# A change to a kernel

A Trainium2 kernel in raw Bass. Each change is traced through the code before it is run; then its result is given, and at the end why.

## The inputs

From the reference program:

~~~python
D_MODEL = 2048
BATCH = 1
SEQ = 256
DEPTH = 1
HEAD_DIM = 64
MIX_WIDTH = D_MODEL
SWA_WIDTH = 3 * MIX_WIDTH // 8
SWA_HEADS = SWA_WIDTH // HEAD_DIM
SWA_KV_HEADS = SWA_HEADS // 3
SWA_GROUP = SWA_HEADS // SWA_KV_HEADS
WINDOW = 128
SWA_BLOCK = 128
REL_BUCKETS = 32
REL_MAX_DIST = 128
GLA_WIDTH = 3 * MIX_WIDTH // 8
GLA_HEADS = 4
GLA_DV = GLA_WIDTH // GLA_HEADS
GLA_DK = GLA_DV // 2
GLA_LOWRANK = 16
GLA_CHUNK = 64
GATE_NORMALIZER = 16.0
GATE_LOG_MIN = -1.0
SB_WIDTH = MIX_WIDTH - SWA_WIDTH - GLA_WIDTH
SB_HEADS = SB_WIDTH // HEAD_DIM
SB_BLOCK = 128
D_FF = 4 * D_MODEL
RMS_EPS = 1e-6
NEG_INF = -1e30
PROJ_SIZES = (
    SWA_WIDTH, SWA_KV_HEADS * HEAD_DIM, SWA_KV_HEADS * HEAD_DIM,
    GLA_HEADS * GLA_DK, GLA_HEADS * GLA_DK, GLA_WIDTH, GLA_WIDTH, GLA_LOWRANK,
    SB_WIDTH, SB_WIDTH, SB_WIDTH,
)
PROJ_WIDTH = sum(PROJ_SIZES)
HEAD_DIM_2 = 128
N_Q_HEADS = 8
N_KV_HEADS = 2
GQA_GROUP = N_Q_HEADS // N_KV_HEADS
ATTN_WIDTH = N_Q_HEADS * HEAD_DIM_2
def setup_inputs(seed=0):
    out = dict(first_inputs(seed))
    for name, value in second_inputs(seed + 1).items():
        if name != "x":
            out[name + "_2"] = value
    return out
def setup_inputs(seed=0):
    import zlib
    import numpy as np
    out = dict(_drawn_inputs(seed))
    spreads = {}
    factors = {'swa_sinks': 4.109,
     'gla_gate_b': 4.218,
     'gla_norm': 3.739,
     'sb_out_norm': 2.838,
     'rel_bias_table_2': 8.0,
     'b_ada_2': 2.762,
     'pre_norm_g_2': 8.0,
     'post_norm_g_2': 8.0,
     'attn_sink_2': 8.0,
     'pool_scale_2': 8.0,
     'b_merge_2': 39.248,
     'swa_out_norm': 2.961}
    for name, (base, spread) in spreads.items():
        noise = np.random.default_rng([zlib.crc32(name.encode()), seed]).standard_normal(out[name].shape)
        drawn = base * np.exp(spread * noise) if base else spread * noise
        out[name] = __import__('jax').numpy.asarray(drawn.astype(out[name].dtype))
    for name, factor in factors.items():
        out[name] = (out[name] * factor).astype(out[name].dtype)
    return out
~~~

## The kernel

This version passes the check below. Parts that the changes do not touch are left out, as marked.

~~~python
import math
from contextlib import ExitStack
import numpy as np
import concourse.bass as bass
from concourse import mybir
from concourse.alu_op_type import AluOpType as ALU
P = 128
D_MODEL = 2048
TOK = 256
NT = TOK // P
KC = D_MODEL // P
NW = 512
D_FF = 4 * D_MODEL
EPS = 1e-6
NEG = -1e30
HD = 64
SWA_HEADS, SWA_KV, SWA_GROUP, SWA_W = 12, 4, 3, 768
GLA_HEADS, GLA_DK, GLA_DV, GLA_RANK, GLA_CHUNK = 4, 96, 192, 16, 64
SB_HEADS, SB_W = 8, 512
Q_HEADS2, KV_HEADS2, HD2 = 8, 2, 128
POOL_SIZES = (2, 4, 8, 16)
PGW = 256
PAD = max(POOL_SIZES) // 2
BUCKETS = 32
WINDOW = 128
TAB = 512
BUCKET_ROWS = BUCKETS + 1
RAW, SPLIT, AHEAD = 8, 4, 3
SUB = 2
WARM_UP = (2, 3, 4)
ADA_W = 3 * D_MODEL // 4
GRP = 32
FOLD = slice(32, 32 + GRP)
ADA_ROWS = 3 * D_MODEL // P
V_MIX, V_MLP, V_PRE, V_GAIN, V_C, V_POOL, V_FIN, V_MER, V_COLS = 0, 16, 32, 48, 64, 80, 88, 104, 136
C_ID, C_TRI, C_REV, C_SUFFIX, C_STRICT, C_NEG, C_ONES, C_CHUNK = range(8)
def constants():
    a, b = np.arange(P)[:, None], np.arange(P)[None, :]
    same = (a // GLA_CHUNK) == (b // GLA_CHUNK)
# ... lines 40 to 45 left out
    def buckets(n, exact, span):
        f = np.float32
        ratio = np.log(np.maximum(n, 1).astype(f) / f(exact)).astype(f) / f(math.log(WINDOW / exact))
        large = exact + (ratio * f(span - exact)).astype(np.int32)
        return np.where(n < exact, n, np.minimum(large, span - 1))
    dist = np.arange(TAB) - (TOK - 1)
    one = np.zeros((2, BUCKET_ROWS, TAB), np.float32)
    causal = np.where((dist >= 0) & (dist < WINDOW), buckets(np.maximum(dist, 0), BUCKETS // 2, BUCKETS), BUCKETS)
    half = BUCKETS // 2
    both = np.where(-dist > 0, half, 0) + buckets(np.abs(dist), half // 2, half)
    both = np.where(np.abs(dist) <= WINDOW, both, BUCKETS)
    one[0, causal, np.arange(TAB)] = 1.0
    one[1, both, np.arange(TAB)] = 1.0
    one = np.ascontiguousarray(one.transpose(1, 0, 2))
# ... lines 60 to 65 left out
SWA_END = SWA_W + 2 * SWA_KV * HD
BLR_AT = SWA_END + 2 * GLA_HEADS * GLA_DK + 2 * GLA_HEADS * GLA_DV
SB_AT = BLR_AT + GLA_RANK
TAIL_AT = SWA_END + 4 * NW
ALL = tuple(range(KC // SUB))
IN_COLS = [(0, NW), (NW, NW), (2 * NW, SWA_END - 2 * NW),
# ... lines 72 to 75 left out
O_BANK = [2, 3, 0, 1]
IN2_TURNED = [2, 4, 4, 4, 4, 4, 4, 4, 4]
def straight_subs():
    def block(w, col, n, pairs, lhs, bank, first=True, last=True, turned=0):
        return [(w, P * SUB * p, col, n, lhs, SUB * p, bank, first and k == 0, last and k == len(pairs) - 1, turned)
                for k, p in enumerate(pairs)]
    first = []
    for b, (col, n) in enumerate(IN_COLS):
# ... lines 84 to 92 left out
    for b, (col, n) in enumerate(IN2_COLS):
# ... lines 94 to 98 left out
STRAIGHT = straight_subs()
QUARTERS = 4
ADA_OPS = [0, 2, 4, 6, 7, 9, 11, 13, 14, 16, 18, 20, 21, 23, 25, 27, 28, 30, 32, 34, 35, 37, 39, 41, 42, 44, 46, 48,
           49, 51, 53, 55]
ADA_LOADS = [5 + 7 * _v // 2 for _v in range(16)]
MLP_SUBS, MERGE_SUBS = 8 * len(ALL), 3 * len(ALL)
PHASE = {}
# ... lines 106 to 111 left out
SUBS = _at
OUT_AT = 8 * len(IN_COLS)
HALVED = 28
STAGES = []
def stage(phase, slot, name, P=0, A=0, D=0, G=0):
    STAGES.append((phase, slot, name, dict(P=P, A=A, D=D, G=G)))
stage("P1", -1, "x_T0", P=2, A=2, D=2)
# ... lines 119 to 122 left out
stage("P1", 7, "in0", A=1)
stage("P1", 9, "vectors", D=1)
stage("P1", 15, "in1", A=1)
stage("P1", 16, "swa_T0", P=1, A=1, D=1)
stage("P1", 17, "swa_T1", P=1, A=1, D=1)
stage("P1", 23, "in2", A=1)
for _g, _s in enumerate((24, 30, 36)):
    stage("P1", _s, f"swa_L{_g}", P=1, D=4)
# ... lines 131 to 242 left out
    for phase, (_, _, turns) in PHASE.items():
# ... lines 244 to 255 left out
BASE, TURN, BY_SLOT = counts()
assert [s[:2] for s in STAGES] == sorted([s[:2] for s in STAGES]), "stages in the order of their slots"
def step(e, name, k, turn=None):
    phase, before_, steps = BASE[name]
    assert 0 <= k <= steps[e], (e, name, k)
    n = before_[e] + k
    return n if turn is None else turn * TURN[phase][e] + n
def done(e, name, turn=None):
    return step(e, name, BASE[name][2][e], turn)
def program(nc, t, out):
    f32, f32r = mybir.dt.float32, mybir.dt.float32r
    ACT = mybir.ActivationFunctionType
    AX = mybir.AxisListType
    ctx = ExitStack()
    with ctx:
        def sem(name):
            return ctx.enter_context(nc.semaphore(name))
        KB = 1024
        base = (nc.sbuf_base + 31) // 32 * 32
        room = nc.sbuf_usable_end - base
        ctx.enter_context(nc.sbuf_tensor("fence", [P, room // 4 - 16], f32))
        def put(name, at, shape, dt=f32):
            size = (4 * int(np.prod(shape[1:])) + 31) // 32 * 32
            assert at + size <= room - 64, (name, at, size, room)
            return nc.alloc_sbuf_tensor_at(name, shape, dt, offset=base + at), at + size
        raw, at = put("raw", 0, [P, RAW, SUB, NW])
        w_hi, at = put("w_hi", at, [P, SPLIT, SUB, NW], f32r)
        w_lo, at = put("w_lo", at, [P, SPLIT, SUB, NW], f32r)
        x, at = put("x_res", at, [P, NT, D_MODEL])
        X_AT = at
        x_pair, at = put("X_pair", at, [P, KC, 2, TOK], f32r)
        x_hi, x_lo = x_pair[:, :, 0, :], x_pair[:, :, 1, :]
        mats, at = put("mats", at, [P, 8, P])
        vecs, at = put("vecs_sb", at, [P, V_COLS])
        stat, at = put("stat", at, [P, 96])
        small, at = put("small", at, [P, 96])
        half, at = put("minus_half", at, [P, 8])
        cs, at = put("c_silu", at, [P, KC])
        ada_v, at = put("ada_v", at, [P, 2, KC])
        pre_g, at = put("pre_gain", at, [P, KC])
        sinks, at = put("sinks", at, [P, SWA_HEADS + Q_HEADS2])
        nsinks, at = put("nsinks", at, [P, SWA_HEADS + Q_HEADS2])
        AR = at
        Y_AT = (room - 64 - 32 * KB) // 32 * 32
        y_pair, _ = put("Y_pair", Y_AT, [P, KC, 2, TOK], f32r)
        y_hi, y_lo = y_pair[:, :, 0, :], y_pair[:, :, 1, :]
        swa, at = put("swa", AR, [P, NT, SWA_END])
        sbp, at = put("sbp", at, [P, NT, 3 * SB_W])
        gla, at = put("gla", at, [P, NT, SB_AT - SWA_END])
        M1_AT = at
        bias1, at = put("bias1", M1_AT, [P, SWA_HEADS, TOK])
        HT_AT = at
        heads_T, at = put("heads_T", HT_AT, [HD, 16, TOK])
        PR_AT = at
        probs, at = put("probs", PR_AT, [P, 1536])
        probs_T, at = put("probs_T", at, [P, 1536])
        soft, at = put("soft", at, [P, 1536])
        assert at <= room - 64, (at, room)
        onehot, _ = put("onehot_sb", PR_AT, [BUCKET_ROWS, 2, TAB])
        rel, _ = put("rel_sb", PR_AT + 4 * KB, [BUCKET_ROWS, SWA_HEADS + Q_HEADS2])
        tab, _ = put("tab_sb", PR_AT + 8 * KB, [SWA_HEADS, 2, TAB])
        GW = GLA_HEADS * GLA_DK
        GV = GLA_HEADS * GLA_DV
        lg, at = put("log_gate", M1_AT, [P, NT, GW])
        e_dec, at = put("e_dec", at, [P, NT, GW])
        e_inv, at = put("e_inv", at, [P, NT, GW])
        e_end, at = put("e_end", at, [P, NT, GW])
        assert at <= HT_AT
        qd_T, at = put("qd_T", HT_AT, [GLA_DK, NT, GLA_HEADS, P])
        ki_T, at = put("ki_T", at, [GLA_DK, NT, GLA_HEADS, P])
        sc_T, at = put("sc_T", at, [P, NT, GLA_HEADS, P])
        blr_T, at = put("blr_T", at, [GLA_RANK + 1, TOK])
        gw, at = put("gw_sb", at, [GLA_RANK + 1, GW])
        dec, at = put("decay", at, [GLA_DK, GLA_HEADS, 2 * NT])
        assert at <= PR_AT
        state, at = put("state", PR_AT, [GLA_DK, 3, GLA_HEADS, GLA_DV])
        k_inv, at = put("k_inv", PR_AT + 9 * KB, [P, NT, GW])
        ada_w, at = put("ada_w", AR, [P, 2, ADA_W])
        hid, at = put("hid", at, [P, NT, NW])
        x_nf, at = put("x_nf", at, [P, NT, NW])
        norm_f, at = put("norm_f", at, [P, D_MODEL])
        acc, at = put("ada_acc", at, [P, ADA_W])
        acc_T, at = put("ada_acc_T", at, [P, ADA_W])
        at = max(at, AR + 48 * KB)
        ada_sum, at = put("ada_sum", at, [P, QUARTERS * ADA_W // GRP])
        gate_T, _ = put("gate_T", at, [KC, P])
        b_ada, at = put("b_ada", at, [ADA_ROWS, P])
        post, at = put("post_gain", at, [KC, P])
        gate_v, at = put("gate_v", at, [P, KC])
        row, at = put("gate_row", at, [P, D_MODEL])
        assert at <= Y_AT, (at, Y_AT)
        y_n, _ = put("y_n", X_AT, [P, NT, D_MODEL])
        tmp_T, _ = put("tmp_T", X_AT + 16 * KB, [P, 4, NW])
        bias2, at2 = put("bias2", X_AT, [P, NT, Q_HEADS2, TOK])
        q2_T, at2 = put("q2_T", at2, [P, Q_HEADS2, TOK])
        k2_T, at2 = put("k2_T", at2, [P, KV_HEADS2, TOK])
        probs2, at2 = put("probs2", at2, [P, 4, TOK])
# ... lines 353 to 355 left out
        ya, at = put("ya", AR, [P, Q_HEADS2, TOK])
        v2, at = put("v2", at, [P, NT, KV_HEADS2 * P])
        probs2_T, at = put("probs2_T", AR + 12 * KB, [P, 4, 2, P])
        ga, at = put("ga", at, [P, 8, TOK])
        yp, _ = put("yp", at, [P, 8, TOK])
        u, at = put("u", at, [P, 8, PAD + TOK + PAD])
        gp, at = put("gp", at, [P, 8, TOK])
        sums, at = put("window_sums", at, [P, 2, 2, PAD + TOK + PAD])
        assert at <= AR + 48 * KB
        pool_edge, _ = put("pool_edge", AR + 10 * KB, [P, 4, 2, PAD])
        sig, at = put("sig", AR, [P, 2, 4, TOK])
        br, _ = put("br", at, [P, 4, TOK])
        m_hi, at = put("M_hi", AR + 16 * KB, [P, KC, TOK], f32r)
        m_lo, at = put("M_lo", at, [P, KC, TOK], f32r)
        o_sb, _ = put("o_sb", AR, [P, NT, D_MODEL])
        sq, _ = put("sq", X_AT, [P, NT, NW])
        G = ctx.enter_context(nc.psum_tensor("G", [P, 2, NT, NW], f32))
        S = ctx.enter_context(nc.psum_tensor("S", [P, 4, NW], f32))
        gate_row = nc.dram_tensor("gate_scratch", (KC, P), f32, kind="Internal").ap()
        scratch = nc.dram_tensor("bias_scratch", (SWA_HEADS + Q_HEADS2, TAB), f32, kind="Internal").ap()
        ident = mats[:, C_ID, :]
        OPER = {"X": (x_hi, x_lo), "Y": (y_hi, y_lo), "M": (m_hi, m_lo)}
        PAIR = {"X": x_pair, "Y": y_pair}
        def token_bank(bank, tt):
            return G[:, bank, tt, :] if bank < 2 else S[:, 2 * (bank - 2) + tt, :]
        S_BANKS = [S[:, k, :] for k in range(4)]
        G_BANKS = [G[:, k // 2, k % 2, :] for k in range(4)]
# ... lines 383 to 386 left out
        pe_side, act_side, dve_side, pool_side = (sem(n) for n in ("pe_side", "act_side", "dve_side", "pool_side"))
        SIDE = dict(P=pe_side, A=act_side, D=dve_side, G=pool_side)
# ... lines 389 to 399 left out
        def enter(eng, name, turn=None):
            phase, before_, _ = BASE[name]
            for e in "PADG":
                if before_[e]:
                    n = before_[e]
                    eng.wait_ge(SIDE[e], n if turn is None else turn * TURN[phase][e] + n)
# ... lines 406 to 429 left out
                                stages(name, i)
        def count(s, loop, k=0):
            return s + k if loop is None else loop[0] * loop[1] + s + k
        def x_chunks(name):
            k = int(name[-1])
            return list(range(4 * k, 4 * k + 4))
        def mix_chunks(name):
            return {"0": [0, 1, 2, 3, 4, 5, 12, 13], "1": [14, 15], "2": list(range(6, 12))}[name[-1]]
        def last_chunks(name):
            k = int(name[-1])
            return list(range(8)) if k == 0 else [2 * k + 6, 2 * k + 7]
        def chunked(tile):
            return tile[:, :, :].rearrange("p a (c q) -> p (a c) q", q=TOK)
        block = ctx.enter_context(nc.Block())
        def width(s):
            a0, n0, _ = PHASE["P1"]
            return STRAIGHT["P1"][s][3] if s < a0 + n0 else NW
        @block.sync
        def _(sp):
            def load(s, loop, w, row0, col, n):
                if s >= RAW:
                    sp.wait_ge(lo_ready, count(s, loop, 1 - RAW))
                k = s % RAW
                sp.dma_start(raw[:, k, :, 0:n], w[row0:row0 + P * SUB, col].rearrange("(c p) n -> p c n", p=P)
                             ).then_inc(raw_in[k], 16)
            def load_dyn(s, loop, w, row0, col):
                sp.wait_ge(lo_ready, count(s, loop, 1 - RAW))
                k = s % RAW
                sp.dma_start(raw[:, k, :, :], w[row0, col].rearrange("(c p) n -> p c n", p=P)
                             ).then_inc(raw_in[k], 16)
            def load_x(k):
                sp.dma_start(x[:, :, NW * k:NW * (k + 1)], t["x"][:, NW * k:NW * (k + 1)]
                             .rearrange("(t p) n -> p t n", p=P)).then_inc(x_in[k], 16)
            def straight(phase):
                at0 = PHASE[phase][0]
                for s, (w, row0, col, n, *_r) in enumerate(STRAIGHT[phase]):
                    if phase == "P1" and s in (1, 3, 5):
                        load_x((s + 1) // 2)
                    load(at0 + s, None, t[w], row0, slice(col, col + n), n)
# ... lines 469 to 505 left out
        def _(pe):
            def swap(out_, in_):
                return nc.tensor.transpose(out_, in_, ident)
# ... lines 509 to 540 left out
            def gemm_pair(s, loop, slot, lhs, c0, banks, first, last):
                pe.wait_ge(lo_ready, count(s, loop, 1))
                both = PAIR[lhs]
                for c in range(SUB):
                    for j, bank in enumerate(banks):
                        cut = slice(P * j, P * (j + 1))
                        nc.tensor.matmul(bank, w_hi[:, s % SPLIT, c, cut],
                                         both[:, c0 + c, :, :].rearrange("p a q -> p (a q)"),
                                         start=first and c == 0, stop=False, skip_group_check=True)
                        ins = nc.tensor.matmul(bank[:, 0:TOK], w_lo[:, s % SPLIT, c, cut], both[:, c0 + c, 0, :],
                                               start=False, stop=last and c == SUB - 1, skip_group_check=True)
                ins.then_inc(used, 1)
            def warm_up(n):
                for _ in range(n):
                    nc.tensor.matmul(S[:, 3, :], soft[:, 0:P], soft[:, 0:NW], start=True, stop=True)
            waits = {}
            def need(phase, s, e, value):
                waits.setdefault((phase, s), []).append((SIDE[e], value))
# ... lines 559 to 645 left out
            def fold(out_, c0, n):
                nc.tensor.matmul(out_, b_ada[:, :], mats[0:ADA_ROWS, C_ID, c0:c0 + n], start=True, stop=False,
                                 skip_group_check=True)
                sums = ada_sum[:, 4 * c0:4 * (c0 + n)].rearrange("p (c q) -> p q c", q=P // GRP)
                for q in range(P // GRP):
                    ins = nc.tensor.matmul(out_[GRP * q:GRP * (q + 1), :], mats[:, C_CHUNK, FOLD], sums[:, q, :],
                                           start=False, stop=True, skip_group_check=True)
                ins.then_inc(pe_side, 1)
            def cols(tile, at=0):
                return lambda c: (lambda tt: tile[:, tt, P * (c - at):P * (c - at + 1)])
            def stages(name, i):
# ... lines 657 to 685 left out
                    nc.tensor.matmul(S[0:SWA_HEADS, 0, :], rel[:, 0:SWA_HEADS], onehot[:, 0, :], start=True, stop=True)
                    nc.tensor.matmul(S[0:Q_HEADS2, 1, :], rel[:, SWA_HEADS:], onehot[:, 1, :],
                                     start=True, stop=True).then_inc(pe_side, 1)
                elif name[:5] in ("swa_T", "sb_T0", "sb_T1"):
                    src, h0 = (swa, 8 * int(name[-1])) if name[0:3] == "swa" else (sbp, 8 * int(name[-1]))
                    for h in range(8):
                        for tt in range(NT):
                            ins = swap(S[0:HD, h // 2, TOK * (h % 2) + P * tt:TOK * (h % 2) + P * (tt + 1)],
                                       src[:, tt, HD * (h0 + h):HD * (h0 + h + 1)])
                    ins.then_inc(pe_side, 1)
                elif name[:5] == "swa_L":
                    g = int(name[-1])
                    S3 = S[:, 0:3, :].rearrange("p a b -> p (a b)")
                    for k in range(6 if g < 2 else 12):
                        h = 6 * g + k if g < 2 else k
                        if g < 2:
                            ins = nc.tensor.matmul(S3[:, TOK * k:TOK * (k + 1)], heads_T[:, h, P:TOK],
                                                   heads_T[:, SWA_HEADS + h // SWA_GROUP, :], start=True, stop=True)
                        else:
                            ins = nc.tensor.matmul(S3[:, P * k:P * (k + 1)], heads_T[:, h, 0:P],
                                                   heads_T[:, SWA_HEADS + h // SWA_GROUP, 0:P], start=True, stop=True)
                    ins.then_inc(pe_side, 1)
                elif name[:5] == "swa_S":
                    for k in range(12):
# ... lines 710 to 724 left out
                                                   start=True, stop=True)
                    ins.then_inc(pe_side, 1)
                elif name[:4] == "sb_Z":
                    for k in range(4):
                        h = 4 * int(name[-1]) + k
                        nc.tensor.matmul(S[:, k // 2, TOK * (k % 2):TOK * (k % 2 + 1)], heads_T[:, SB_HEADS + h, 0:P],
                                         heads_T[:, h, :], start=True, stop=True)
                        ins = nc.tensor.matmul(S[:, 2, P * k:P * (k + 1)], heads_T[:, SB_HEADS + h, P:TOK],
                                               heads_T[:, h, P:TOK], start=True, stop=True)
                    ins.then_inc(pe_side, 1)
                elif name[:4] == "sb_S":
                    pe.wait_ge(const_in, 48)
# ... lines 737 to 743 left out
                                     start=True, stop=True).then_inc(pe_side, 1)
                elif name[:4] == "sb_V":
                    for k in range(4):
                        h = 4 * int(name[-1]) + k
                        v = 2 * SB_W + HD * h
                        w0 = probs_T[:, TOK * k:TOK * (k + 1)]
                        nc.tensor.matmul(S[:, 3, HD * k:HD * (k + 1)], w0[:, 0:P], sbp[:, 0, v:v + HD],
                                         start=True, stop=True)
                        o_ = S[:, 3, TOK + HD * k:TOK + HD * (k + 1)]
                        nc.tensor.matmul(o_, w0[:, P:TOK], sbp[:, 0, v:v + HD], start=True, stop=False)
                        ins = nc.tensor.matmul(o_, probs_T[:, 2 * NW + P * k:2 * NW + P * (k + 1)],
                                               sbp[:, 1, v:v + HD], start=False, stop=True)
# ... lines 756 to 851 left out
        def _(act):
            def main(s, loop, slot, *_r):
                k = s % RAW
                n = width(s)
                v = 16 * (s // RAW + 1)
                act.wait_ge(raw_in[k], v if loop is None else loop[0] * (16 * loop[1] // RAW) + v)
                if s >= SPLIT:
                    act.wait_ge(used, count(s, loop, 1 - SPLIT))
                nc.scalar.activation(w_hi[:, s % SPLIT, :, 0:n], raw[:, k, :, 0:n], ACT.Copy).then_inc(hi_ready, 1)
# ... lines 861 to 877 left out
            def mean_square(name, tile, n, col):
                flat = S[:, :, :].rearrange("p a b -> p (a b)")
                for tt in range(NT):
                    if tt:
                        act.wait_ge(act_side, step("A", name, tt))
                    nc.scalar.activation(flat[:, 0:n], tile(tt), ACT.Square, scale=n ** -0.5,
                                         accum_out=stat[:, col + tt:col + tt + 1]).then_inc(act_side, 1)
            def stages(name, i):
# ... lines 886 to 912 left out
                elif name == "bias_tab":
                    act.wait_ge(pe_side, done("P", name))
                    nc.scalar.activation(tab[:, 0, :], S[0:SWA_HEADS, 0, :], ACT.Copy)
                    nc.scalar.activation(tab[0:Q_HEADS2, 1, :], S[0:Q_HEADS2, 1, :], ACT.Copy).then_inc(act_side, 1)
                elif name[:3] == "inb":
                    b = int(name[3:])
# ... lines 919 to 933 left out
                elif name[:2] == "in":
# ... lines 935 to 937 left out
                    col, n = IN_COLS[b]
                    dst, a = (swa, 0) if col < SWA_END else (sbp, SB_AT) if col >= SB_AT else (gla, SWA_END)
                    for tt in range(NT):
                        ins = nc.scalar.activation(dst[:, tt, col - a:col - a + n], G[:, b % 2, tt, 0:n], ACT.Copy,
                                                   scale=stat[:, 2 + tt:3 + tt])
                    ins.then_inc(act_side, 1)
                elif name in ("swa_T0", "swa_T1", "sb_T0", "sb_T1"):
                    act.wait_ge(pe_side, done("P", name))
                    h0 = 8 * int(name[-1])
                    nc.scalar.activation(heads_T[:, h0:h0 + 4, :], S[0:HD, 0:2, :].rearrange("p a (h q) -> p (a h) q", h=2),
                                         ACT.Copy).then_inc(act_side, 1)
                elif name[:5] == "swa_E":
                    g = int(name[-1])
# ... lines 951 to 956 left out
                    act.wait_ge(dve_side, step("D", f"swa_L{g}", 4))
                    nc.scalar.activation(small[:, 48:48 + nh], small[:, 24:24 + nh], ACT.Exp).then_inc(act_side, 1)
                elif name[:5] == "swa_S":
                    act.wait_ge(pe_side, done("P", name))
                    nc.scalar.activation(probs_T[:, 0:1024], S[:, 0:2, :].rearrange("p a b -> p (a b)"),
                                         ACT.Copy).then_inc(act_side, 1)
                elif name == "swa_N":
                    mean_square(name, lambda tt: swa[:, tt, 0:SWA_W], SWA_W, 4)
                elif name == "sb_N":
                    mean_square(name, lambda tt: sbp[:, tt, 0:SB_W], SB_W, 8)
                elif name[:4] == "sb_Z":
                    act.wait_ge(pe_side, done("P", name))
                    nc.scalar.activation(probs[:, :], S[:, 0:3, :].rearrange("p a b -> p (a b)"), ACT.Copy,
                                         scale=HD ** -0.5).then_inc(act_side, 1)
                    nc.scalar.activation(probs_T[:, :], S[:, 0:3, :].rearrange("p a b -> p (a b)"), ACT.Abs,
                                         scale=HD ** -0.5).then_inc(act_side, 1)
                elif name[:4] == "sb_P":
                    nc.scalar.activation(probs_T[:, :], probs_T[:, :], ACT.Exp, scale=-1.0).then_inc(act_side, 1)
                    act.wait_ge(act_side, step("A", name, 1))
                    nc.scalar.activation(soft[:, :], probs_T[:, :], ACT.Ln, bias=1.0).then_inc(act_side, 1)
                elif name[:4] == "sb_W":
                    nc.scalar.activation(probs_T[:, :], probs[:, :], ACT.Exp).then_inc(act_side, 1)
                elif name == "gla_A":
                    act.wait_ge(pe_side, done("P", name))
                    nc.scalar.activation(blr_T[0:GLA_RANK, :], S[0:GLA_RANK, 0, 0:TOK], ACT.Copy).then_inc(act_side, 1)
                elif name == "gla_B":
                    act.wait_ge(pe_side, done("P", name))
                    nc.scalar.activation(e_dec[:, :, :], S[:, 1:3, 0:GW], ACT.Abs).then_inc(act_side, 1)
                    act.wait_ge(act_side, step("A", name, 1))
                    nc.scalar.activation(e_inv[:, :, :], e_dec[:, :, :], ACT.Exp, scale=-1.0).then_inc(act_side, 1)
                    act.wait_ge(act_side, step("A", name, 2))
                    nc.scalar.activation(e_end[:, :, :], e_inv[:, :, :], ACT.Ln, bias=1.0).then_inc(act_side, 1)
                elif name == "gla_C":
                    act.wait_ge(pe_side, done("P", name))
# ... lines 991 to 995 left out
                elif name == "gla_E":
                    act.wait_ge(pe_side, done("P", name))
                    nc.scalar.activation(qd_T[:, :, :, :], S[0:GLA_DK, 0:2, :].rearrange("p t (h q) -> p t h q", h=4),
                                         ACT.Copy).then_inc(act_side, 1)
                elif name == "gla_O":
                    act.wait_ge(pe_side, done("P", name))
# ... lines 1002 to 1090 left out
        def _(dve):
            def main(s, loop, slot, phase=None, i=None, local=None):
# ... lines 1093 to 1096 left out
                if phase == "P2" and local in ADA_OPS:
# ... lines 1098 to 1104 left out
                    else:
                        dve.wait_ge(ada_free, i * 32 + 2 * v + hf + 2)
                        nc.vector.scalar_tensor_tensor(a, w, cs[:, v:v + 1], a, ALU.mult, ALU.add).then_inc(ada_free, 1)
            def halves(name, hi, lo, chunks, i=None, gain=None):
                enter(dve, name, i)
                if name == "x_T0":
                    dve.wait_ge(vecs_in, 16)
                for k in range(len(chunks) // 2):
# ... lines 1113 to 1118 left out
                    else:
# ... lines 1120 to 1123 left out
                        ins.then_inc(dve_side, 1)
            def add_halves(dst, four):
                banks = four[:, :, :].rearrange("p b (h q) -> p b q h", h=2) if four is S else \
                    four[:, :, :, :].rearrange("p a b (h q) -> p (a b) q h", h=2)
                return nc.vector.tensor_reduce(dst, banks, axis=AX.X, op=ALU.add)
            def wide(ap, n):
                return ap.unsqueeze(2).broadcast_to([ap.shape[0], ap.shape[1], n])
            def softmax_max(name, score, bias, nh, sink0, scale):
                src, dst = score
                nc.vector.scalar_tensor_tensor(dst, src, scale, bias, ALU.mult, ALU.add).then_inc(dve_side, 1)
                dve.wait_ge(dve_side, step("D", name, 1))
                nc.vector.tensor_reduce(small[:, 0:nh], dst, axis=AX.X, op=ALU.max).then_inc(dve_side, 1)
                dve.wait_ge(dve_side, step("D", name, 2))
                nc.vector.scalar_tensor_tensor(small[:, 12:12 + nh], small[:, 0:nh], -1.0, nsinks[:, sink0:sink0 + nh],
                                               ALU.mult, ALU.min).then_inc(dve_side, 1)
                dve.wait_ge(dve_side, step("D", name, 3))
                nc.vector.tensor_tensor(small[:, 24:24 + nh], sinks[:, sink0:sink0 + nh], small[:, 12:12 + nh],
                                        ALU.add).then_inc(dve_side, 1)
            def softmax_sum(name, nh):
                first_step = 1 if name[:5] == "win_M" else 2
                nc.vector.tensor_tensor(small[:, 60:60 + nh], small[:, 36:36 + nh], small[:, 48:48 + nh],
                                        ALU.add).then_inc(dve_side, 1)
                dve.wait_ge(dve_side, step("D", name, first_step))
                nc.vector.reciprocal(small[:, 72:72 + nh], small[:, 60:60 + nh]).then_inc(dve_side, 1)
            def stages(name, i):
                if not BASE[name][2]["D"]:
# ... lines 1150 to 1157 left out
                if name == "mod":
                    dve.wait_ge(pe_side, done("P", name))
                    nc.vector.tensor_copy(ada_v[:, 0, :], G[:, 1, 0, 0:KC])
                    nc.vector.scalar_tensor_tensor(ada_v[:, 1, :], G[:, 1, 0, KC:2 * KC], 1.0, pre_g[:, :],
                                                   ALU.add, ALU.mult).then_inc(dve_side, 1)
                    return
                if name in ("h2_T0", "h2_scale"):
# ... lines 1165 to 1185 left out
                    dve.wait_ge(act_side, done("A", "down3", QUARTERS - 1))
                else:
                    enter(dve, name, i)
                if name in ("swa_T0", "swa_T1", "sb_T0", "sb_T1"):
                    dve.wait_ge(pe_side, done("P", name))
                    h0 = 8 * int(name[-1])
                    nc.vector.tensor_copy(heads_T[:, h0 + 4:h0 + 8, :], S[0:HD, 2:4, :].rearrange("p a (h q) -> p (a h) q", h=2)
                                          ).then_inc(dve_side, 1)
                elif name[:5] == "swa_L":
                    g = int(name[-1])
                    dve.wait_ge(pe_side, done("P", name))
                    if g == 0:
                        dve.wait_ge(bias1_in, 16)
                    S3 = S[:, 0:3, :].rearrange("p a b -> p (a b)")
                    if g < 2:
                        softmax_max(name, (S3.rearrange("p (h k) -> p h k", h=6), soft[:, :].rearrange("p (h k) -> p h k", h=6)),
                                    bias1[:, 6 * g:6 * g + 6, ::-1], 6, 6 * g, HD ** -0.5)
                    else:
                        softmax_max(name, (S3.rearrange("p (h k) -> p h k", h=12), soft[:, :].rearrange("p (h k) -> p h k", h=12)),
                                    bias1[:, :, P - 1::-1], 12, 0, HD ** -0.5)
                elif name[:5] == "swa_S":
                    dve.wait_ge(pe_side, done("P", name))
                    nc.vector.tensor_copy(probs_T[:, 1024:1536], S[:, 2, :]
                                          ).then_inc(dve_side, 1)
                    softmax_sum(name, 6 if int(name[-1]) < 2 else 12)
                elif name[:5] == "swa_V":
# ... lines 1212 to 1214 left out
                    nc.vector.tensor_tensor(swa[:, tt, HD * h0:HD * (h0 + nh)].rearrange("p (h d) -> p h d", d=HD),
                                            S[:, 2:4, :].rearrange("p a b -> p (a b)")[:, 0:HD * nh].rearrange("p (h d) -> p h d", d=HD),
                                            wide(small[:, 72:72 + nh], HD), ALU.mult).then_inc(dve_side, 1)
                elif name in ("swa_M", "sb_M"):
                    tile, n, c = (swa, SWA_W, 6) if name == "swa_M" else (sbp, SB_W, 10)
# ... lines 1220 to 1222 left out
                elif name[:4] == "sb_Q":
                    nc.vector.scalar_tensor_tensor(soft[:, :], probs[:, :], 0.0, soft[:, :], ALU.max, ALU.add).then_inc(dve_side, 1)
                    dve.wait_ge(dve_side, step("D", name, 1))
                    strict = mats[:, C_STRICT, :].unsqueeze(1).broadcast_to([P, 4, P])
# ... lines 1227 to 1230 left out
                elif name[:4] == "sb_S":
# ... lines 1232 to 1238 left out
                    nc.vector.tensor_tensor(a, a, neg, ALU.add)
                    nc.vector.tensor_tensor(b, b, neg, ALU.add).then_inc(dve_side, 1)
                elif name[:4] == "sb_V":
                    dve.wait_ge(pe_side, done("P", name))
# ... lines 1243 to 1327 left out
                elif name == "fin_stat":
                    nc.vector.tensor_reduce(stat[:, 80:84], stat[:, 64:80].rearrange("p (t n) -> p t n", t=4), axis=AX.X,
                                            op=ALU.add).then_inc(dve_side, 1)
                    dve.wait_ge(dve_side, step("D", name, 1))
                    nc.vector.tensor_scalar(stat[:, 84:86], stat[:, 80:82], EPS, None, ALU.add).then_inc(dve_side, 1)
                    dve.wait_ge(dve_side, step("D", name, 2))
                    nc.vector.scalar_tensor_tensor(stat[:, 86:88], stat[:, 84:86], EPS, stat[:, 82:84],
                                                   ALU.mult, ALU.add).then_inc(dve_side, 1)
                elif name[:5] == "x_fin":
                    tt = int(name[-1])
# ... lines 1338 to 1351 left out
                elif name[:5] == "win_L":
                    g = int(name[-1])
                    dve.wait_ge(pe_side, done("P", name))
                    if g == 0:
                        dve.wait_ge(bias2_in, 32)
                    h0 = 4 * (g // 2)
                    softmax_max(name, (S[:, 0:2, :].rearrange("p a (h k) -> p (a h) k", h=2), probs2[:, :, :]),
                                bias2[:, g % 2, h0:h0 + 4, ::-1], 4, SWA_HEADS + h0, HD2 ** -0.5)
                elif name[:5] == "win_S":
                    dve.wait_ge(pe_side, done("P", name))
                    nc.vector.tensor_copy(probs2_T[:, 2:4, :, :], S[:, 1, :].rearrange("p (h k q) -> p h k q", h=2, k=2)
# ... lines 1363 to 1374 left out
                elif name in ("pool_0", "pool_1", "pool_2", "pool_3"):
# ... lines 1376 to 1379 left out
                    for k in range(g + 1):
# ... lines 1381 to 1383 left out
                        nc.vector.tensor_tensor(sums[:, k % 2, :, lo:hi], from_[:, :, lo - back:hi - back],
                                                from_[:, :, lo + on:hi + on], ALU.add).then_inc(dve_side, 1)
                        dve.wait_ge(dve_side, step("D", name, k + 1))
                    total = sums[:, g % 2, :, PAD:PAD + TOK]
# ... lines 1388 to 1454 left out
            def one_over_rms(name, src, dst, n, k0=0):
                nc.gpsimd.tensor_scalar(stat[:, dst:dst + n], stat[:, src:src + n], EPS, None, ALU.add).then_inc(pool_side, 1)
                pool.wait_ge(pool_side, step("G", name, k0 + 1))
                nc.gpsimd.tensor_tensor(stat[:, dst:dst + n], stat[:, dst:dst + n], half[:, 0:n], ALU.pow).then_inc(pool_side, 1)
            def load(dst, src, arrived):
                pool.dma_start(dst, src).then_inc(arrived, 16)
            def skewed(at_, heads):
                ap = scratch[:, :]
                return bass.AP(tensor=ap.tensor, offset=at_, ap=[[1, P], [TAB, heads], [1, TOK]])
# ... lines 1464 to 1528 left out
WEIGHTS = ("w_in", "w_out", "w_mlp_in", "w_mlp_out", "w_ada_2", "w_in_2", "w_merge_2", "w_branch_attn_2",
           "w_branch_pool_2", "w_out_2", "w_pool_group_2", "gla_gate_w")
def kernel(**inputs):
# ... lines 1532 to 1534 left out
    def by_feature(v):
        return v.reshape(-1, P).T
# ... lines 1537 to 1548 left out
    t = {k: nc.dram_tensor(f"in_{k}", v.shape, mybir.dt.from_np(v.dtype), kind="ExternalInput").ap()
         for k, v in arrays.items()}
    out = nc.dram_tensor("out", (TOK, D_MODEL), mybir.dt.float32, kind="ExternalOutput").ap()
# ... lines 1552 to 1555 left out
~~~

## The check

Each version is built for the chip and then run in the instruction-level simulator with its race detector on. The run must end, and the outputs must be finite and agree with the reference within bounds. A version can fail by a data race, a semaphore race, a deadlock, NaN or inf, wrong values, a read of memory that it has not written, or a refusal by the build. The simulator fills memory that was never written with NaN and refuses most reads of bytes that still belong to an earlier tile. The race detector takes semaphore waits and drains, with what follows from them, as order. Queue order serves between TensorE's matmuls and transposes, except in the row-tile case below; on another engine it does not order a compute instruction's write after an earlier compute instruction's read, whatever the distance. It also counts as data races, when nothing orders them, two engines on one PSUM bank and 32-partition quadrant, reads included; two matmuls from different row tiles of one tiling mode into one bank and quadrant; and two Pool instructions in which different Q7 cores both read or both write the same 16 partitions, the cores being counted from each operand's start partition. A wait on an engine's compute instruction covers its earlier compute instructions. Most reads of SBUF or PSUM bytes last written under another tensor's name are refused, padding included.

## Change 1, to the kernel above

~~~diff
--- before.py
+++ after.py
@@ -112,6 +112,9 @@
 SUBS = _at
 OUT_AT = 8 * len(IN_COLS)
 HALVED = 28
+SWA_PAIRS = [(0, 3), (1, 4), (2, 5), (6, 9), (7, 10), (8, 11), (12, 13), (14, 15)]
+SWA_ORDER = [(0, 3, 1, 4, 2, 5), (6, 9, 7, 10, 8, 11), (0, 3, 1, 4, 2, 5, 6, 9, 7, 10, 8, 11)]
+SB_ORDER = (0, 2, 1, 3)
 STAGES = []
 def stage(phase, slot, name, P=0, A=0, D=0, G=0):
     STAGES.append((phase, slot, name, dict(P=P, A=A, D=D, G=G)))
@@ -123,8 +126,7 @@
 stage("P1", 7, "in0", A=1)
 stage("P1", 9, "vectors", D=1)
 stage("P1", 15, "in1", A=1)
-stage("P1", 16, "swa_T0", P=1, A=1, D=1)
-stage("P1", 17, "swa_T1", P=1, A=1, D=1)
+stage("P1", 16, "swa_T", P=1, A=1, D=1)
 stage("P1", 23, "in2", A=1)
 for _g, _s in enumerate((24, 30, 36)):
     stage("P1", _s, f"swa_L{_g}", P=1, D=4)
@@ -305,7 +307,8 @@
         M1_AT = at
         bias1, at = put("bias1", M1_AT, [P, SWA_HEADS, TOK])
         HT_AT = at
-        heads_T, at = put("heads_T", HT_AT, [HD, 16, TOK])
+        heads_T, _ = put("heads_T", HT_AT, [P, 8, TOK])
+        at = HT_AT + 16 * KB
         PR_AT = at
         probs, at = put("probs", PR_AT, [P, 1536])
         probs_T, at = put("probs_T", at, [P, 1536])
@@ -430,6 +433,16 @@
                                 stages(name, i)
         def count(s, loop, k=0):
             return s + k if loop is None else loop[0] * loop[1] + s + k
+        def swa_head(h):
+            p, up = next((p, h == pair[1]) for p, pair in enumerate(SWA_PAIRS) if h in pair)
+            return heads_T[HD * up:HD * (up + 1), p, :]
+        def moved_heads(b, to, from_):
+            low, high = (to[:, 6 * HD * k:6 * HD * (k + 1)].rearrange("p (n u d) -> p u n d", u=2, d=HD) for k in range(2))
+            heads = from_.rearrange("p (h d) -> p h d", d=HD)
+            if b == 0:
+                return [(low, heads[:, 0:6, :].rearrange("p (u n) d -> p u n d", u=2)), (high[:, 0, 0:2, :], heads[:, 6:8, :])]
+            return [(high[:, 0, 2, :], heads[:, 0, :]), (high[:, 1, :, :], heads[:, 1:4, :]),
+                    (to[:, SWA_W:SWA_W + SWA_KV * HD], from_[:, NW - SWA_KV * HD:])]
         def x_chunks(name):
             k = int(name[-1])
             return list(range(4 * k, 4 * k + 4))
@@ -686,24 +699,29 @@
                     nc.tensor.matmul(S[0:SWA_HEADS, 0, :], rel[:, 0:SWA_HEADS], onehot[:, 0, :], start=True, stop=True)
                     nc.tensor.matmul(S[0:Q_HEADS2, 1, :], rel[:, SWA_HEADS:], onehot[:, 1, :],
                                      start=True, stop=True).then_inc(pe_side, 1)
-                elif name[:5] in ("swa_T", "sb_T0", "sb_T1"):
-                    src, h0 = (swa, 8 * int(name[-1])) if name[0:3] == "swa" else (sbp, 8 * int(name[-1]))
-                    for h in range(8):
+                elif name == "swa_T":
+                    for p in range(len(SWA_PAIRS)):
                         for tt in range(NT):
-                            ins = swap(S[0:HD, h // 2, TOK * (h % 2) + P * tt:TOK * (h % 2) + P * (tt + 1)],
-                                       src[:, tt, HD * (h0 + h):HD * (h0 + h + 1)])
+                            ins = swap(S[:, p // 2, TOK * (p % 2) + P * tt:TOK * (p % 2) + P * (tt + 1)],
+                                       swa[:, tt, P * p:P * (p + 1)])
+                    ins.then_inc(pe_side, 1)
+                elif name in ("sb_T0", "sb_T1"):
+                    c = SB_W * int(name[-1])
+                    for p in range(4):
+                        for tt in range(NT):
+                            ins = swap(S[:, p // 2, TOK * (p % 2) + P * tt:TOK * (p % 2) + P * (tt + 1)],
+                                       sbp[:, tt, c + P * p:c + P * (p + 1)])
                     ins.then_inc(pe_side, 1)
                 elif name[:5] == "swa_L":
                     g = int(name[-1])
-                    S3 = S[:, 0:3, :].rearrange("p a b -> p (a b)")
-                    for k in range(6 if g < 2 else 12):
-                        h = 6 * g + k if g < 2 else k
+                    S2 = S[:, :, :].rearrange("p (u a) b -> p u (a b)", u=2)
+                    for h in SWA_ORDER[g]:
+                        q, keys = swa_head(h), swa_head(SWA_HEADS + h // SWA_GROUP)
+                        up, k = h // SWA_GROUP % 2, h % SWA_GROUP + SWA_GROUP * (h // 6) * (g == 2)
                         if g < 2:
-                            ins = nc.tensor.matmul(S3[:, TOK * k:TOK * (k + 1)], heads_T[:, h, P:TOK],
-                                                   heads_T[:, SWA_HEADS + h // SWA_GROUP, :], start=True, stop=True)
+                            ins = nc.tensor.matmul(S2[:, up, TOK * k:TOK * (k + 1)], q[:, P:TOK], keys, start=True, stop=True)
                         else:
-                            ins = nc.tensor.matmul(S3[:, P * k:P * (k + 1)], heads_T[:, h, 0:P],
-                                                   heads_T[:, SWA_HEADS + h // SWA_GROUP, 0:P], start=True, stop=True)
+                            ins = nc.tensor.matmul(S2[:, up, P * k:P * (k + 1)], q[:, 0:P], keys[:, 0:P], start=True, stop=True)
                     ins.then_inc(pe_side, 1)
                 elif name[:5] == "swa_S":
                     for k in range(12):
@@ -725,12 +743,17 @@
                                                    start=True, stop=True)
                     ins.then_inc(pe_side, 1)
                 elif name[:4] == "sb_Z":
-                    for k in range(4):
-                        h = 4 * int(name[-1]) + k
-                        nc.tensor.matmul(S[:, k // 2, TOK * (k % 2):TOK * (k % 2 + 1)], heads_T[:, SB_HEADS + h, 0:P],
-                                         heads_T[:, h, :], start=True, stop=True)
-                        ins = nc.tensor.matmul(S[:, 2, P * k:P * (k + 1)], heads_T[:, SB_HEADS + h, P:TOK],
-                                               heads_T[:, h, P:TOK], start=True, stop=True)
+                    for part in range(2):
+                        for h in range(4):
+                            half_, pair = slice(HD * (h % 2), HD * (h % 2 + 1)), 2 * int(name[-1]) + h // 2
+                            q, keys = heads_T[half_, pair, :], heads_T[half_, 4 + pair, :]
+                            k = SB_ORDER.index(h)
+                            if part == 0:
+                                nc.tensor.matmul(S[:, k // 2, TOK * (k % 2):TOK * (k % 2 + 1)], keys[:, 0:P], q,
+                                                 start=True, stop=True)
+                            else:
+                                ins = nc.tensor.matmul(S[:, 2 + k // 2, P * (k % 2):P * (k % 2 + 1)], keys[:, P:TOK],
+                                                       q[:, P:TOK], start=True, stop=True)
                     ins.then_inc(pe_side, 1)
                 elif name[:4] == "sb_S":
                     pe.wait_ge(const_in, 48)
@@ -744,12 +767,12 @@
                                      start=True, stop=True).then_inc(pe_side, 1)
                 elif name[:4] == "sb_V":
                     for k in range(4):
-                        h = 4 * int(name[-1]) + k
-                        v = 2 * SB_W + HD * h
+                        h = SB_ORDER[k]
+                        v = 2 * SB_W + HD * (4 * int(name[-1]) + h)
                         w0 = probs_T[:, TOK * k:TOK * (k + 1)]
-                        nc.tensor.matmul(S[:, 3, HD * k:HD * (k + 1)], w0[:, 0:P], sbp[:, 0, v:v + HD],
+                        nc.tensor.matmul(S[:, 3, HD * h:HD * (h + 1)], w0[:, 0:P], sbp[:, 0, v:v + HD],
                                          start=True, stop=True)
-                        o_ = S[:, 3, TOK + HD * k:TOK + HD * (k + 1)]
+                        o_ = S[:, 3, TOK + HD * h:TOK + HD * (h + 1)]
                         nc.tensor.matmul(o_, w0[:, P:TOK], sbp[:, 0, v:v + HD], start=True, stop=False)
                         ins = nc.tensor.matmul(o_, probs_T[:, 2 * NW + P * k:2 * NW + P * (k + 1)],
                                                sbp[:, 1, v:v + HD], start=False, stop=True)
@@ -938,13 +961,18 @@
                     col, n = IN_COLS[b]
                     dst, a = (swa, 0) if col < SWA_END else (sbp, SB_AT) if col >= SB_AT else (gla, SWA_END)
                     for tt in range(NT):
-                        ins = nc.scalar.activation(dst[:, tt, col - a:col - a + n], G[:, b % 2, tt, 0:n], ACT.Copy,
-                                                   scale=stat[:, 2 + tt:3 + tt])
+                        for to, from_ in moved_heads(b, swa[:, tt, :], G[:, b % 2, tt, :]) if b < 2 else [
+                                (dst[:, tt, col - a:col - a + n], G[:, b % 2, tt, 0:n])]:
+                            ins = nc.scalar.activation(to, from_, ACT.Copy, scale=stat[:, 2 + tt:3 + tt])
                     ins.then_inc(act_side, 1)
-                elif name in ("swa_T0", "swa_T1", "sb_T0", "sb_T1"):
+                elif name == "swa_T":
                     act.wait_ge(pe_side, done("P", name))
-                    h0 = 8 * int(name[-1])
-                    nc.scalar.activation(heads_T[:, h0:h0 + 4, :], S[0:HD, 0:2, :].rearrange("p a (h q) -> p (a h) q", h=2),
+                    nc.scalar.activation(heads_T[:, 0:4, :], S[:, 0:2, :].rearrange("p a (h q) -> p (a h) q", h=2),
+                                         ACT.Copy).then_inc(act_side, 1)
+                elif name in ("sb_T0", "sb_T1"):
+                    act.wait_ge(pe_side, done("P", name))
+                    p = 4 * int(name[-1])
+                    nc.scalar.activation(heads_T[:, p:p + 2, :], S[:, 0, :].rearrange("p (h q) -> p h q", h=2),
                                          ACT.Copy).then_inc(act_side, 1)
                 elif name[:5] == "swa_E":
                     g = int(name[-1])
@@ -966,10 +994,10 @@
                     mean_square(name, lambda tt: sbp[:, tt, 0:SB_W], SB_W, 8)
                 elif name[:4] == "sb_Z":
                     act.wait_ge(pe_side, done("P", name))
-                    nc.scalar.activation(probs[:, :], S[:, 0:3, :].rearrange("p a b -> p (a b)"), ACT.Copy,
-                                         scale=HD ** -0.5).then_inc(act_side, 1)
-                    nc.scalar.activation(probs_T[:, :], S[:, 0:3, :].rearrange("p a b -> p (a b)"), ACT.Abs,
-                                         scale=HD ** -0.5).then_inc(act_side, 1)
+                    for dst, f in ((probs, ACT.Copy), (probs_T, ACT.Abs)):
+                        nc.scalar.activation(dst[:, 0:2 * NW], S[:, 0:2, :].rearrange("p a b -> p (a b)"), f, scale=HD ** -0.5)
+                        nc.scalar.activation(dst[:, 2 * NW:3 * NW].rearrange("p (a b) -> p a b", a=2), S[:, 2:4, 0:TOK], f,
+                                             scale=HD ** -0.5).then_inc(act_side, 1)
                 elif name[:4] == "sb_P":
                     nc.scalar.activation(probs_T[:, :], probs_T[:, :], ACT.Exp, scale=-1.0).then_inc(act_side, 1)
                     act.wait_ge(act_side, step("A", name, 1))
@@ -1128,9 +1156,10 @@
                 return nc.vector.tensor_reduce(dst, banks, axis=AX.X, op=ALU.add)
             def wide(ap, n):
                 return ap.unsqueeze(2).broadcast_to([ap.shape[0], ap.shape[1], n])
-            def softmax_max(name, score, bias, nh, sink0, scale):
-                src, dst = score
-                nc.vector.scalar_tensor_tensor(dst, src, scale, bias, ALU.mult, ALU.add).then_inc(dve_side, 1)
+            def softmax_max(name, parts, dst, nh, sink0, scale):
+                for src, to, bias in parts:
+                    ins = nc.vector.scalar_tensor_tensor(to, src, scale, bias, ALU.mult, ALU.add)
+                ins.then_inc(dve_side, 1)
                 dve.wait_ge(dve_side, step("D", name, 1))
                 nc.vector.tensor_reduce(small[:, 0:nh], dst, axis=AX.X, op=ALU.max).then_inc(dve_side, 1)
                 dve.wait_ge(dve_side, step("D", name, 2))
@@ -1186,23 +1215,32 @@
                     dve.wait_ge(act_side, done("A", "down3", QUARTERS - 1))
                 else:
                     enter(dve, name, i)
-                if name in ("swa_T0", "swa_T1", "sb_T0", "sb_T1"):
-                    dve.wait_ge(pe_side, done("P", name))
-                    h0 = 8 * int(name[-1])
-                    nc.vector.tensor_copy(heads_T[:, h0 + 4:h0 + 8, :], S[0:HD, 2:4, :].rearrange("p a (h q) -> p (a h) q", h=2)
+                if name == "swa_T":
+                    dve.wait_ge(pe_side, done("P", name))
+                    nc.vector.tensor_copy(heads_T[:, 4:8, :], S[:, 2:4, :].rearrange("p a (h q) -> p (a h) q", h=2)
+                                          ).then_inc(dve_side, 1)
+                elif name in ("sb_T0", "sb_T1"):
+                    dve.wait_ge(pe_side, done("P", name))
+                    p = 4 * int(name[-1]) + 2
+                    nc.vector.tensor_copy(heads_T[:, p:p + 2, :], S[:, 1, :].rearrange("p (h q) -> p h q", h=2)
                                           ).then_inc(dve_side, 1)
                 elif name[:5] == "swa_L":
                     g = int(name[-1])
                     dve.wait_ge(pe_side, done("P", name))
                     if g == 0:
                         dve.wait_ge(bias1_in, 16)
-                    S3 = S[:, 0:3, :].rearrange("p a b -> p (a b)")
+                    S2 = S[:, :, :].rearrange("p (u a) b -> p u (a b)", u=2)
+                    kw = TOK if g < 2 else P
                     if g < 2:
-                        softmax_max(name, (S3.rearrange("p (h k) -> p h k", h=6), soft[:, :].rearrange("p (h k) -> p h k", h=6)),
-                                    bias1[:, 6 * g:6 * g + 6, ::-1], 6, 6 * g, HD ** -0.5)
+                        parts = [(6 * g, S2[:, :, 0:3 * kw], soft[:, :])]
                     else:
-                        softmax_max(name, (S3.rearrange("p (h k) -> p h k", h=12), soft[:, :].rearrange("p (h k) -> p h k", h=12)),
-                                    bias1[:, :, P - 1::-1], 12, 0, HD ** -0.5)
+                        parts = [(6 * a, S2[:, :, 3 * kw * a:3 * kw * (a + 1)], soft[:, 6 * kw * a:6 * kw * (a + 1)])
+                                 for a in range(2)]
+                    softmax_max(name, [(score.rearrange("p u (n k) -> p u n k", k=kw),
+                                        dst.rearrange("p (u n k) -> p u n k", u=2, k=kw),
+                                        bias1[:, h0:h0 + 6, kw - 1::-1].rearrange("p (u n) k -> p u n k", u=2))
+                                       for h0, score, dst in parts],
+                                soft[:, :].rearrange("p (h k) -> p h k", k=kw), 6 if g < 2 else 12, 6 * g if g < 2 else 0, HD ** -0.5)
                 elif name[:5] == "swa_S":
                     dve.wait_ge(pe_side, done("P", name))
                     nc.vector.tensor_copy(probs_T[:, 1024:1536], S[:, 2, :]
@@ -1355,8 +1393,8 @@
                     if g == 0:
                         dve.wait_ge(bias2_in, 32)
                     h0 = 4 * (g // 2)
-                    softmax_max(name, (S[:, 0:2, :].rearrange("p a (h k) -> p (a h) k", h=2), probs2[:, :, :]),
-                                bias2[:, g % 2, h0:h0 + 4, ::-1], 4, SWA_HEADS + h0, HD2 ** -0.5)
+                    softmax_max(name, [(S[:, 0:2, :].rearrange("p a (h k) -> p (a h) k", h=2), probs2[:, :, :],
+                                        bias2[:, g % 2, h0:h0 + 4, ::-1])], probs2[:, :, :], 4, SWA_HEADS + h0, HD2 ** -0.5)
                 elif name[:5] == "win_S":
                     dve.wait_ge(pe_side, done("P", name))
                     nc.vector.tensor_copy(probs2_T[:, 2:4, :, :], S[:, 1, :].rearrange("p (h k q) -> p h k q", h=2, k=2)
~~~

### Trace

1. Hunks in order.
- Constants: `SWA_PAIRS`, `SWA_ORDER`, `SB_ORDER`.
- Stages: `swa_T0`/`swa_T1` become one `swa_T` at slot 16 with P=1, A=1, D=1.
- `heads_T` becomes [128, 8, 256]; `at = HT_AT + 16 * KB`.
- New helpers `swa_head` and `moved_heads`.
- PE: `swa_T`, `sb_T*`, `swa_L*` (now S banks 0-3), `sb_Z*` (now S banks 0-3), `sb_V` head order.
- ACT: `in0`/`in1` scatter head columns; `swa_T`, `sb_T*` and `sb_Z*` evacuations.
- DVE: `softmax_max` takes parts; `swa_T`, `sb_T*`, `swa_L*`, `win_L*` callers.

2. Space. Old `heads_T` took 16·256·4 = 16 KiB per partition. The new one takes 8 KiB, and `at` is set to the old end, so `PR_AT` and everything after stay in place. New bytes are partitions 64-127 of the first 8 KiB. There `qd_T` and `ki_T` (4 KiB each) were already aliased on partitions 0-63, so the lifetimes were already exclusive. `heads_T` is rewritten before `sb_Z`: ACT writes pairs 0:2 and 4:6, DVE 2:4 and 6:8, all on 128 partitions. Every byte is covered.

3. Does `moved_heads` place the columns as the pairs say? For b=0, `low` splits columns 0:384 as (n=3, u=2, d=64), and the source heads 0:6 as h = 3u+n. Pair n gets heads n and 3+n: (0,3), (1,4), (2,5). Heads 6, 7 go to `high[:, 0, 0:2]`, pairs 3 and 4 low. For b=1 the source starts at head 8: `heads[:, 0]` goes to pair 5 low, `heads[:, 1:4]` = 9, 10, 11 to pairs 3, 4, 5 high. `from_[:, 256:]` is the four key heads, going to columns 768:1024, natural pairs (12,13), (14,15). b=2 (1024, width 256) is V and takes the old path. All 1024 columns are written once.

4. ACT legality there: source PSUM, destination SBUF, at most three free dims plus partition, equal shapes. The operand layout in the Trainium skill's SBUF page is 4-D beside a channel count, so it fits. Only the last of several ACT instructions increments, and by the check's rule a wait on it covers the earlier ones. The A count stays 1.

5. `swa_T`. p=0 writes bank 0 columns 0:256, p=1 256:512, p=7 bank 3 256:512. Input is [128,128], output 128 partitions, identity 128 square. ACT reads banks 0-1 and DVE banks 2-3 after `done("P", name)`, so no bank is shared. Pair p lands in `heads_T[:, p]`. Counts are one per engine, as declared; slots 15, 16, 23 stay sorted. Whether left-out lines still name `swa_T0` cannot be seen.

6. `swa_L` row tiles: could two of them meet in one bank? `up = h // 3 % 2`: h=0-2 gives 0, 3-5 gives 1, 6-8 gives 0, 9-11 gives 1. `swa_head(h)` gives the same half by the pairs. Keys `12 + h // 3` are 12 low, 13 high, 14 low, 15 high: again the same half, so lhsT and rhs agree on partitions. `S2[:, up]` is banks 0-1 for row 0 and banks 2-3 for row 64. g=0: h=0 in bank 0 0:256, h=3 in bank 2 0:256, h=5 (k=2) in bank 3 0:256. g=2: h=11 has k = 2+3 = 5, bank 3 columns 128:256; k=3 ends at 512 inside its bank. The PSUM page forbids different row tiles in one bank at once; the `up` index keeps them apart.

7. Bank 3 is new in `swa_L`. DVE reads it in `swa_V` (`S[:, 2:4, :]`). `enter` waits each engine's `before_` count, hence earlier stages' reads; the walk calling it for PE is partly left out, but stages already reuse banks 0-2 under that ordering. `warm_up` also writes bank 3; its call sites are left out, and the old `swa_T` already used bank 3.

8. `swa_L` on DVE. g<2: score [P, 2, 3, 256] from `S2[:, :, 0:768]`, destination index 3u+n, bias heads 6g+3u+n with 255::-1. That is natural order. g=2: part a reads columns 384a:384(a+1), writes `soft[:, 768a:768(a+1)]`, bias 6a..6a+5 with 127::-1. The head at k = n+3a, u is 6a+3u+n: natural. Every read column was written. The max reads `soft` as 6×256 or 12×128 after step 1, incremented by the last part. Only one tensor input is PSUM. Later `swa_E`, `swa_S`, `swa_V` thus meet the same order as before.

9. `sb_T*`. c=0 or 512, pairs 0-3 in banks 0 and 1. ACT reads bank 0 to pairs p:p+2, DVE bank 1 to p+2:p+4. Query pairs land at 0-3, keys at 4-7. `sb_Z` asks `heads_T[half_, pair]` and `4 + pair` with pair = 2g + h//2, half h%2: global head 4g+h sits exactly there.

10. `sb_Z` banks. `SB_ORDER.index`: h=0→0, 1→2, 2→1, 3→3. Part 0: h=0, 2 (row 0) in bank 0; h=1, 3 (row 64) in bank 1. Part 1: h=0, 2 in bank 2, h=1, 3 in bank 3, columns 0:256. Row tiles again own separate banks. Bank 2 had row 64 in `swa_L`, but many stages' evacuations separate them. `ins` last belongs to part 1, h=3, the final PE instruction.

11. `sb_Z` on ACT. Banks 0-1 give positions 256k; `S[:, 2:4, 0:TOK]` gives 1024 + 256·(k//2) + 128·(k%2) = 1024 + 128k. Unwritten columns 256:512 of banks 2-3 are not read. Two increments, one per function, match the two printed before. Position k holds head `SB_ORDER[k]`.

12. `sb_V`. k=1 takes h=2: probabilities at slot 1, V at 1024+64(4g+2), output columns 64·2 and 256+128. Output is natural, so the DVE copy and `sb_N` are unaffected. The accumulating pair stays adjacent, and other starts clear bits, not data. Masks in `sb_Q` broadcast over four slots, blind to head; the left-out `sb_S` lines deal with suffix sums and cannot be read in full.

13. `win_L` passes one part with the former operands, and its four steps remain. `mean_square` for `swa_N` sums swa 0:768 after `swa_V` wrote them in natural order, so the paired Q layout does not leak out.

14. Weighing: no fault was followed to an end. The riskiest access is the row-64 matmul beside the row-0 ones, closed by `S2[:, up, ...]` and `S[:, 2 + k // 2, ...]`. What remains is unseen code naming the old stages or bank 3 in `warm_up`. The forecast is a pass.

Verdict before the run: it passes the check (chance of passing: 86 in 100).

### Result

The version passed the check. It also gave the right result on a Trainium2 chip.

## Why change 1 passed

A near version failed with a data race:

~~~text
PsumBankConflict: PSUM bank conflict (core 0): PE WRITE(S) and the earlier PE WRITE(S) both use PSUM bank 5, partitions 0-31, and nothing orders them: the earlier instruction is PE instruction #357 and engine PE is only synchronized with PE instructions through #343. PSUM collision: two Tensor Engine matmuls from different row tiles (stationary operands at SBUF partitions 64 and 0, tiling mode 64x128) write the same PSUM bank quadrant (partitions 0-127 and 0-127) without ordering. The PE array runs different row tiles of one tiling mode concurrently; on trn2 this is NRT error 1004 (PSUM_COLLISION) at 4 or more fp32 columns per matmul and silently wrong sums at 1-2 columns.
[cut]
~~~

From that version to this one (the hunks that bear on the fault; 3 others are left out):

~~~diff
--- before.py
+++ after.py
@@ -114,5 +114,5 @@
 HALVED = 28
 SWA_PAIRS = [(0, 3), (1, 4), (2, 5), (6, 9), (7, 10), (8, 11), (12, 13), (14, 15)]
-SWA_ORDER = [(0, 3, 1, 4, 2, 5), (6, 9, 7, 10, 8, 11), (8, 3, 6, 10, 7, 11, 0, 4, 1, 5, 2, 9)]
+SWA_ORDER = [(0, 3, 1, 4, 2, 5), (6, 9, 7, 10, 8, 11), (0, 3, 1, 4, 2, 5, 6, 9, 7, 10, 8, 11)]
 SB_ORDER = (0, 2, 1, 3)
 STAGES = []
@@ -715,12 +715,12 @@
                 elif name[:5] == "swa_L":
                     g = int(name[-1])
-                    S3 = S[:, 0:3, :].rearrange("p a b -> p (a b)")
+                    S2 = S[:, :, :].rearrange("p (u a) b -> p u (a b)", u=2)
                     for h in SWA_ORDER[g]:
                         q, keys = swa_head(h), swa_head(SWA_HEADS + h // SWA_GROUP)
+                        up, k = h // SWA_GROUP % 2, h % SWA_GROUP + SWA_GROUP * (h // 6) * (g == 2)
                         if g < 2:
-                            k = h - 6 * g
-                            ins = nc.tensor.matmul(S3[:, TOK * k:TOK * (k + 1)], q[:, P:TOK], keys, start=True, stop=True)
+                            ins = nc.tensor.matmul(S2[:, up, TOK * k:TOK * (k + 1)], q[:, P:TOK], keys, start=True, stop=True)
                         else:
-                            ins = nc.tensor.matmul(S3[:, P * h:P * (h + 1)], q[:, 0:P], keys[:, 0:P], start=True, stop=True)
+                            ins = nc.tensor.matmul(S2[:, up, P * k:P * (k + 1)], q[:, 0:P], keys[:, 0:P], start=True, stop=True)
                     ins.then_inc(pe_side, 1)
                 elif name[:5] == "swa_S":
~~~

It could most easily have broken in `swa_L`, where one stage issues matmuls from two row tiles: `swa_head` puts `q` and `keys` at partitions 0-63 or 64-127. The line that keeps it right is `up, k = h // SWA_GROUP % 2, ...` with `S2[:, up, ...]`: heads of the low half write S banks 0-1, heads of the high half S banks 2-3.

The near version wrote `S3[:, TOK * k:TOK * (k + 1)]` with `k = h - 6 * g`. In order `(0, 3, 1, 4, 2, 5)`, head 3 (partition 64) writes columns 768:1024 and head 2 (partition 0) writes 512:768, both in S bank 1. G fills four banks, so if PSUM is allocated in the printed order S bank 1 is bank 5, as reported. The pair is likely these two; the message does not name the heads. In g=2, `P * h` also mixes rows: heads 8 and 10 share S bank 2.

The deciding rule is in the PSUM skill page and the message alike: TensorE matmuls from different row tiles of one tiling mode may not write one bank and quadrant unordered, although queue order serves other TensorE pairs. In the kernel before the change all heads lay at partitions 0-63, a single row tile.

`sb_Z` keeps the same separation through `SB_ORDER.index(h)` and `2 + k // 2`.

The trace in hindsight. The forecast was right. Step 6 decided it: it computed `up` for all twelve heads, matched it to the partition halves and placed the row tiles in separate S banks. Step 10 did the same for `sb_Z`. Steps 7 and 10 rest partly on left-out lines for the ordering between stages, step 12 on the unseen `sb_S` lines, step 5 on unseen uses of the old stage names. The pass settles those doubts for the simulator, and the correct chip result agrees.

To carry over. When heads are packed at partitions 0-63 and 64-127 so that matmuls use two row tiles, list for every matmul its row tile and its PSUM bank and quadrant, and check that no bank and quadrant receives both in one tiling mode within an unsynchronized run on TensorE, whatever the issue order.
